# A change to a kernel

A Trainium2 kernel in raw Bass. Each change is traced through the code before it is run; then its result is given, and at the end why.

## The inputs

From the reference program:

~~~python
D_MODEL = 1024
BATCH = 1
SEQ = 512
DEPTH = 1
N_MEM = 256
XATTN_HEADS = 4
XATTN_HEAD_DIM = D_MODEL // XATTN_HEADS
D_FF = 2816
GLA_HEADS = 4
GLA_DK = 64
GLA_DV = 128
GLA_KEY_W = GLA_HEADS * GLA_DK
GLA_VAL_W = GLA_HEADS * GLA_DV
GATE_RANK = 16
GATE_TAU = 16.0
CHUNK = 64
CONV_W = 512
CONV_K = 3
D_MIX = GLA_VAL_W + CONV_W
EPS = 1e-6
IN_SPLITS = (GLA_KEY_W, GLA_KEY_W, GLA_VAL_W, GLA_VAL_W, GATE_RANK, GATE_RANK,
             CONV_W, CONV_W, CONV_W)
D_IN = sum(IN_SPLITS)
DEPTH_2 = 2
N_MIXERS = 2
N_META = 16
N_HEADS = 16
QK_NOPE_DIM = 64
QK_ROPE_DIM = 32
QK_HEAD_DIM = QK_NOPE_DIM + QK_ROPE_DIM
V_HEAD_DIM = 64
Q_LORA_RANK = 384
KV_LORA_RANK = 256
ROPE_THETA = 10000.0
Q_BLOCK = 128
POOL_WINDOWS = (2, 4, 8, 16)
N_POOL_GROUPS = len(POOL_WINDOWS)
POOL_GROUP_DIM = D_MODEL // N_POOL_GROUPS
CONV_WIDTH = 3
NORM_EPS = 1e-6
N_MLA_LAYERS = len(range(0, DEPTH_2, N_MIXERS))
N_POOL_LAYERS = DEPTH_2 - N_MLA_LAYERS
_drawn_inputs = setup_inputs
def setup_inputs(seed=0):
    out = dict(first_inputs(seed))
    for name, value in second_inputs(seed + 1).items():
        if name != "x":
            out[name + "_2"] = value
    return out
def setup_inputs(seed=0):
    import zlib
    import numpy as np
    out = dict(_drawn_inputs(seed))
    spreads = {}
    factors = {'ffn1_norm': 3.031,
     'gla_norm': 5.481,
     'conv_b': 3.444,
     'xattn_norm': 8.0,
     'mem_norm': 7.861,
     'ffn2_norm': 5.431,
     'ffn_conv_b_2': 5.291}
    for name, (base, spread) in spreads.items():
        noise = np.random.default_rng([zlib.crc32(name.encode()), seed]).standard_normal(out[name].shape)
        drawn = base * np.exp(spread * noise) if base else spread * noise
        out[name] = __import__('jax').numpy.asarray(drawn.astype(out[name].dtype))
    for name, factor in factors.items():
        out[name] = (out[name] * factor).astype(out[name].dtype)
    return out
~~~

## The kernel

This version passes the check below. Parts that the changes do not touch are left out, as marked.

~~~python
from contextlib import ExitStack
import numpy as np
import concourse.bass as bass
from concourse import mybir
F32 = mybir.dt.float32
F32R = mybir.dt.float32r
U32 = mybir.dt.uint32
ALU = mybir.AluOpType
ACT = mybir.ActivationFunctionType
AX = mybir.AxisListType
P = 128
D = 1024
KD = D // P
S1 = 512
META = 16
S2 = S1 + META
CW = S2 // 2
F = 2816
FT = F // P
PARTS = ((0, 8), (8, 8), (16, 6))
EPS = 1e-6
MEM = 256
# ... lines 23 to 25 left out
MH, NOPE, ROPE, VD = 16, 64, 32, 64
# ... lines 27 to 32 left out
C_ID, C_ONE, C_MF, C_MB, C_NEG, C_NEGM, C_DUP, C_ROPE, C_COR, C_RST = 0, 128, 256, 384, 512, 640, 656, 784, 1312, 1376
# ... lines 34 to 70 left out
class Signal:
    def __init__(self, sem):
        self.sem = sem
        self.order = {}
        self.done = 0
# ... lines 76 to 81 left out
    def inc(self, ins, key):
        self.done += 1
        assert self.order[key] == self.done, (key, self.done)
        ins.then_inc(self.sem, 1)
    def wait(self, eng, key):
        eng.wait_ge(self.sem, self.order[key])
# ... lines 88 to 99 left out
def program(nc, ctx, A, out):
    def sb(name, shape, dt=F32, scope=ctx):
        return scope.enter_context(nc.sbuf_tensor(name, shape, dt))
    def sem(name):
        return ctx.enter_context(nc.semaphore(name))
    X = sb("X", [P, KD, S2])
# ... lines 106 to 108 left out
    w_hi = sb("w_hi", [P, SPLIT, SLOT], F32R)
    w_lo = sb("w_lo", [P, SPLIT, SLOT], F32R)
    const = sb("const", [P, C_END])
    cols = sb("cols", [P, len(GROUP_ROWS), P])
    acc = sb("acc", [P, S2])
# ... lines 114 to 120 stand in the diff
    def column(name, index, tile, n=1):
        for g, group in enumerate(GROUP_ROWS):
            at = 0
            for nm, ix, rows in group:
                if nm == name and ix == index:
# ... lines 126 to 134 left out
    M = sb("M", [P, KD, S2], scope=ffn_scope)
# ... lines 136 to 177 left out
    m_ms = sb("m_ms", [P, MEM + 2], scope=xat)
    m_sd = sb("m_sd", [P, MEM + 2], scope=xat)
    m_rn = sb("m_rn", [P, MEM + 2], scope=xat)
    m_rt = sb("m_rt", [P, MEM + 2], scope=xat)
# ... lines 182 to 188 left out
    mla = ExitStack()
# ... lines 190 to 215 left out
    PS = [ctx.enter_context(nc.psum_tensor(f"PS{i}", [P, 2, 512], F32)) for i in range(4)]
# ... lines 217 to 220 left out
    unit_read = sem("unit_read")
    x_hi = sem("x_hi")
    x_lo = sem("x_lo")
    sq_done = sem("sq_done")
    acc_done = sem("acc_done")
    norm_sum = sem("norm_sum")
    norm_ms = sem("norm_ms")
    norm_sd = sem("norm_sd")
# ... lines 229 to 236 left out
    post_added = sem("post_added")
# ... lines 238 to 244 left out
    act_step = sem("act_step")
    pool_step = sem("pool_step")
    x_ready = Signal(sem("x_ready"))
# ... lines 248 to 250 left out
    act_mix = Signal(sem("act_mix"))
    dve_mix = Signal(sem("dve_mix"))
    pe_x = Signal(sem("pe_x"))
    act_x = Signal(sem("act_x"))
    dve_x = Signal(sem("dve_x"))
# ... lines 256 to 307 left out
    PHASE = {}
    def phase(name, segs):
        PHASE[name] = sum(4 * s.count if isinstance(s, Loop) else 1 for s in SEGS)
# ... lines 311 to 319 left out
    FLAT = []
# ... lines 321 to 326 left out
    NUNITS = len(FLAT)
# ... lines 328 to 383 left out
    def hi_to(act, n):
        while hi_next[0] <= min(n, NUNITS - 1):
            act_hi(act, hi_next[0], 0, FLAT[hi_next[0]])
            hi_next[0] += 1
    def psv(pair, blk):
        return PS[pair][:, 0, :] if blk == 1 else PS[pair][:, :, 0:CW]
# ... lines 390 to 395 left out
    def xt(m, blk):
        return X[:, m, META:S2] if blk == 1 else X[:, m, 0:S2]
    def hi(m, blk):
        return XHI[:, m, 0:width(blk)]
    def lo(m, blk):
        return XLO[:, m, 0:width(blk)]
    def pe_unit(pe, n, it, u, ahi, alo, outs, ready=None, cols0=0, signal=True, wait=True):
        if wait:
            if n >= 4 or not (isinstance(it, int) and it == 0):
                pe.wait_ge(unit_read, later(n, it, -3))
            pe.wait_ge(lo_done, later(n, it, 1))
        s = n % SPLIT
        for k in range(u.kt):
            if ready:
                ready(k)
            c0 = k * u.cols + cols0
            wh, wl = w_hi[:, s, c0:c0 + P], w_lo[:, s, c0:c0 + P]
            for ps, c, w in outs:
                nc.tensor.matmul(ps, wh, ahi(k)[:, c:c + w], start=(k == 0), stop=False)
            for ps, c, w in outs:
                nc.tensor.matmul(ps, wh, alo(k)[:, c:c + w], start=False, stop=False)
            for ps, c, w in outs:
                ins = nc.tensor.matmul(ps, wl, ahi(k)[:, c:c + w], start=False, stop=(k == u.kt - 1))
        if signal:
            ins.then_inc(unit_summed, 1)
    def outs_of(pair, blk):
        return [(PS[pair][:, c, 0:w], c0, w) for c, c0, w in chunks(blk)]
    def pe_norm(pe, s, pair, blk, source=acc, need=None):
        if need is None:
            pe.wait_ge(acc_done, KD * s + KD)
# ... lines 426 to 431 stand in the diff
            n[0] += 1
            ins.then_inc(sm, 1)
            eng.wait_ge(sm, n[0])
# ... lines 435 to 440 stand in the diff
    def act_loop(act, count, body):
        body(0)
        if count > 2:
            with act.Fori(1, count - 1) as it:
# ... lines 445 to 454 left out
    def first(it):
        return isinstance(it, int) and it == 0
    def act_split(act, d, m, j, blk, gain):
        nc.scalar.activation(hi(m, blk), xt(m, blk), ACT.Identity, scale=gain(m)).then_inc(x_hi, 1)
    def act_square(act, s, m, j, src, w):
        if not (static(m) and KD * s + m < 2):
            act.wait_ge(acc_done, m + (KD * s - 1))
        nc.scalar.activation(sq[:, j % 2, 0:w], src, ACT.Square).then_inc(sq_done, 1)
    def dve_split(dve, d, m, blk, gain):
        dve.wait_ge(x_hi, m + (KD * d + 1))
        nc.vector.scalar_tensor_tensor(lo(m, blk), xt(m, blk), gain(m), hi(m, blk).bitcast(F32), ALU.mult,
                                       ALU.subtract).then_inc(x_lo, 1)
    def dve_acc(dve, s, m, j, w):
        dve.wait_ge(sq_done, m + (KD * s + 1))
        if static(m) and m == 0:
            nc.vector.tensor_copy(acc[:, 0:w], sq[:, 0, 0:w]).then_inc(acc_done, 1)
        else:
            dve.wait_ge(acc_done, m + KD * s)
# ... lines 473 to 487 stand in the diff
        dve.wait_ge(norm_sd, s + 1)
        w += rc
        newton(link, rn[:, 0:w], ms[:, 0:w], rt[:, 0:w], sd[:, 0:w])
    def gain_of(name, index):
# ... lines 492 to 495 left out
    G_POST = [gain_of("norm_mix_post_2", i) for i in range(2)]
    G_FPRE = [gain_of("norm_ffn_pre_2", i) for i in range(2)]
    G_FPOST = [gain_of("norm_ffn_post_2", i) for i in range(2)]
    GROUP_SIZES = [sum(r for _, _, r in group) for group in GROUP_ROWS]
    def act_start(act):
# ... lines 501 to 511 left out
        for k in range(KD):
            x_ready.wait(act, ("x", k))
            act_split(act, D_FFN1, k, k, 1, G_FFN1)
            act_square(act, S_FFN1, k, k, xt(k, 1), S1)
    NDMA = sum(len(g) for g in GROUP_ROWS)
    def pe_start(pe):
# ... lines 518 to 528 left out
        for k in range(KD):
            pair = (k + 2) % 4
            if k == 2:
                pe.wait_ge(cols_ready, len(GROUP_ROWS))
            if k == 3:
                x_ready.wait(pe, "meta")
            if k >= 4:
                x_ready.wait(pe, ("x", k - 4))
            for t in range(S1 // P):
                ins = nc.tensor.transpose(PS[pair][:, 0, t * P:(t + 1) * P], x_in[:, t, k * P:(k + 1) * P], ident)
            turned.inc(ins, ("x", k))
        x_ready.wait(pe, ("x", KD - 1))
    def dve_start(dve):
# ... lines 542 to 545 left out
        turned.wait(dve, "meta")
        x_ready.inc(nc.vector.tensor_copy(X[:, :, 0:META], PS[1][:, 1, 0:KD * META].rearrange("p (k t) -> p k t", k=KD)),
                    "meta")
        for k in range(KD):
            turned.wait(dve, ("x", k))
# ... lines 551 to 575 stand in the diff
            def down(it, n=n, f0=f0):
                for j in range(4):
                    ready = None
                    if first(it) and j == 0:
                        ready = lambda k: pe.wait_ge(hid_lo, inv * FT + f0 + k + 1)
                    pe_unit(pe, n + j, it, FLAT[n + j], lambda k: h_hi[:, k, 0:width(blk)],
                            lambda k: h_lo[:, k, 0:width(blk)], outs_of((n + j) % 4, blk), ready)
            run_loop(pe, 2, down)
            n += KD
    def act_ffn(act, name, blk, inv, s, after):
        n = PHASE[name]
        w = width(blk)
        cb = (inv - 2) * FT
        for pi, (f0, nt) in enumerate(PARTS):
            count = nt // 2
            def look(it, n, j, count):
                if static(it):
                    if n + j + 2 + 4 * it < NUNITS:
                        act_hi(act, n + j + 2, it, FLAT[n + j + 2 + 4 * it])
                else:
                    act_hi(act, n + j + 2, it, FLAT[n + (j + 2) % 4])
            def up(it, n=n, pi=pi, f0=f0, count=count):
                for a in range(2):
                    g = (inv * FT + f0 + a) + 2 * it
                    look(it, n, 2 * a, count)
                    if first(it) and pi == 0 and a == 0:
                        act_sqrt(act, s, w)
                    act.wait_ge(unit_read, later(n, it, 2 * a + 1))
                    if blk == 2:
                        f = (f0 + a) + 2 * it
                        nc.scalar.activation(g_conv[:, :], g_buf[:, 2:], ACT.Identity, scale=tap(inv - 2, 2, f),
# ... lines 607 to 612 left out
                    if blk == 2:
                        act.wait_ge(unit_read, later(n, it, 2 * a + 2))
                        nc.scalar.activation(u_conv[:, :], u_buf[:, 2:], ACT.Identity, scale=tap(inv - 2, 2, f + FT),
# ... lines 616 to 620 left out
            def down(it, n=n, pi=pi):
                for j in range(4):
                    look(it, n, j, 2)
                    if pi == len(PARTS) - 1:
# ... lines 625 to 633 left out
    def dve_ffn(dve, link, name, blk, inv, s, after):
# ... lines 635 to 641 left out
        r = sv(rn[:, 0:w], blk)
        n_down = None
        for pi, (f0, nt) in enumerate(PARTS):
            def up(it, n=n, f0=f0):
                for a in range(2):
                    g = (inv * FT + f0 + a) + 2 * it
                    f = (f0 + a) + 2 * it
                    for b, (buf, cv_) in enumerate(((g_buf, g_conv), (u_buf, u_conv))):
                        m = n + 2 * a + b
                        dst = buf[:, 2:2 + w] if blk == 2 else buf[:, 0:w]
                        dve.wait_ge(unit_summed, later(m, it, 1))
                        nc.vector.tensor_tensor(sv(dst, blk), psv(m % 4, blk), r, ALU.mult).then_inc(unit_read, 1)
                        if blk == 2:
# ... lines 655 to 657 left out
                            nc.vector.scalar_tensor_tensor(cv_[:, :], buf[:, 1:1 + w], tap(inv - 2, 1, ft), cv_[:, :],
                                                           ALU.mult, ALU.add).then_inc(conv_mid, 1)
                            dve.wait_ge(conv_mid, ci)
                            nc.vector.scalar_tensor_tensor(cv_[:, :], buf[:, 0:w], tap(inv - 2, 0, ft), cv_[:, :],
                                                           ALU.mult, ALU.add).then_inc(conv_done, 1)
# ... lines 663 to 674 left out
            def down(it, n=n, pi=pi, n_down=n_down):
                for j in range(4):
                    m = j + 4 * it
                    dve.wait_ge(unit_summed, later(n, it, j + 1))
                    ps = psv((n + j) % 4, blk)
                    if pi:
                        dve.wait_ge(unit_read, later(n_down, it, j + 1))
                    if blk == 1:
                        nc.vector.scalar_tensor_tensor(xt(m, 1), ps, 0.5, xt(m, 1), ALU.mult, ALU.add).then_inc(unit_read, 1)
                    elif pi == 0:
                        nc.vector.tensor_copy(sv(M[:, m, :], 2), ps).then_inc(unit_read, 1)
                    else:
                        nc.vector.tensor_tensor(sv(M[:, m, :], 2), ps, sv(M[:, m, :], 2), ALU.add).then_inc(unit_read, 1)
                    if pi == len(PARTS) - 1:
                        after(m, j)
            run_loop(dve, 2, down)
            n_down = n
            n += KD
# ... lines 693 to 714 stand in the diff
            act.wait_ge(post_added, KD * i + k + 1)
# ... lines 716 to 723 stand in the diff
                                          X[:, k, META + t * P:META + (t + 1) * P], ident)
            turned.inc(ins, ("out", t))
    def dve_out(dve):
        for t in range(S1 // P):
# ... lines 728 to 732 left out
    act_mix.declare("abs", "exp", "ln", "eq", "es", "ek", *[("r", j) for j in range(4)], *[("ktc", i) for i in range(4)],
                    *[("tap", j) for j in range(4)],
                    ("osq", 0), ("osq", 1), ("osd", 0), ("osq", 2), ("osd", 1), ("osq", 3), ("osd", 2), ("osd", 3))
# ... lines 736 to 747 left out
    def pe_mixer(pe):
        n = PHASE["mix"]
        H, L = (lambda k: hi(k, 1)), (lambda k: lo(k, 1))
        def unit(j, ready=None):
            pe_unit(pe, n + j, 0, FLAT[n + j], H, L, outs_of((n + j) % 4, 1), ready)
        unit(0, lambda k: pe.wait_ge(x_lo, KD * D_MIX + k + 1))
        pr_ = (n + 3) % 4
        pe.wait_ge(unit_read, n)
        pe_norm(pe, S_MIX, pr_, 1)
        for t in range(4):
            ins = nc.tensor.matmul(PS[pr_][:, 1, t:t + 1], acc[:, t * P:(t + 1) * P], ones[:, 0:1], start=True, stop=True)
        ins.then_inc(norm_sum, 1)
# ... lines 760 to 769 left out
        act_mix.wait(pe, "abs")
# ... lines 771 to 792 left out
        for j in range(4):
            for jj in range(2 if j < 4 else 0):
                unit(13 + 2 * j + jj)
            if j == 0:
                act_mix.wait(pe, ("ktc", 3))
# ... lines 798 to 836 left out
        def output_norm(h):
            act_mix.wait(pe, ("osq", h))
            dve_mix.wait(pe, ("att", 2 if h < 2 else 3))
            pe_mix.inc(nc.tensor.matmul(SIDE[h], ones, osq[h], start=True, stop=True), ("osum", h))
# ... lines 841 to 852 left out
        for j in range(KD):
# ... lines 854 to 856 left out
            pe_unit_order(pe, m, H, L, 1, lambda at: pe.wait_ge(x_lo, KD * D_MIXO + at + 1) if j == 0 else None)
    def pe_unit_order(pe, n, ahi, alo, blk, ready):
        u = FLAT[n]
# ... lines 860 to 862 left out
        for at, k in enumerate(MIXO_ORDER):
            ready(at)
            wh, wl = w_hi[:, s, k * P:(k + 1) * P], w_lo[:, s, k * P:(k + 1) * P]
            for ps, c, w in outs_of(n % 4, blk):
                nc.tensor.matmul(ps, wh, ahi(k)[:, c:c + w], start=(at == 0), stop=False)
                nc.tensor.matmul(ps, wh, alo(k)[:, c:c + w], start=False, stop=False)
                ins = nc.tensor.matmul(ps, wl, ahi(k)[:, c:c + w], start=False, stop=(at == u.kt - 1))
        ins.then_inc(unit_summed, 1)
    osq = [o_sq[:, h % 2, :] for h in range(4)]
    def act_mixer(act):
        n = PHASE["mix"]
        hi_to(act, n + 2)
        dve_mix.wait(act, "gz")
        act.dma_start(gate_w[0:16, 0:256], A["gate_fwd_w"][0]).then_inc(small_in, 16)
        act.dma_start(gate_w[16:32, 256:512], A["gate_bwd_w"][0]).then_inc(small_in, 16)
# ... lines 878 to 884 stand in the diff
            link(nc.scalar.activation(t1[:, i, :], SIDE[i], ACT.Abs, bias=gb[i]))
        dve_mix.wait(act, ("min", 3))
        act_mix.inc(nc.scalar.activation(t1[:, 3, :], SIDE[3], ACT.Abs, bias=gb[3]), "abs")
        act_mix.wait(act, "abs")
        act_mix.inc(nc.scalar.activation(t1[:, :, :], t1[:, :, :], ACT.Exp, scale=-1.0), "exp")
        act_mix.wait(act, "exp")
        act_mix.inc(nc.scalar.activation(t1[:, :, :], t1[:, :, :], ACT.Ln, bias=1.0), "ln")
        hi_to(act, n + 5)
        dve_mix.wait(act, "scan")
        act_mix.inc(nc.scalar.activation(t3[:, :, :], t1[:, :, :], ACT.Exp, scale=1.0 / 16), "eq")
        hi_to(act, n + 6)
        dve_mix.wait(act, "diff")
        link(nc.scalar.activation(dec[:, :, :], tot[:, :, :], ACT.Exp, scale=1.0 / 16))
        act_mix.inc(nc.scalar.activation(t2[:, :, :], t2[:, :, :], ACT.Exp, scale=1.0 / 16), "es")
        act_mix.wait(act, "eq")
        act_mix.inc(nc.scalar.activation(t1[:, :, :], t1[:, :, :], ACT.Exp, scale=-1.0 / 16), "ek")
        hi_to(act, n + 10)
        for j in range(4):
            hi_to(act, n + 9 + j + 2)
            act.wait_ge(unit_read, n + 9 + j + 1)
            act_mix.inc(nc.scalar.activation(r_act[:, j, :], mtmp[:, j % 2, :], ACT.Silu), ("r", j))
        for i in range(4):
            pe_mix.wait(act, ("kt", i))
            act_mix.inc(nc.scalar.activation(kst_tok[:, i, :, :], SIDE[i].rearrange("p (t f) -> p t f", t=4), ACT.Copy),
                        ("ktc", i))
        hi_to(act, n + 18)
        for j in range(4):
            hi_to(act, n + 17 + j + 2)
            dve_mix.wait(act, ("u", j))
            act_mix.inc(nc.scalar.activation(cv[:, j, :], cu[:, j, 1:S1 + 1], ACT.Identity,
                                             scale=column("conv_w", (0, 1), j), bias=column("conv_b", 0, j)), ("tap", j))
# ... lines 916 to 918 left out
        for j in range(4):
            dve_mix.wait(act, ("c", j))
            nc.scalar.activation(hi(4 + j, 1), cv[:, j, :], ACT.Copy).then_inc(x_hi, 1)
        def square(h):
            pe_mix.wait(act, ("o", h))
# ... lines 924 to 930 stand in the diff
        square(0)
        square(1)
        root(0)
        split(0)
# ... lines 935 to 942 left out
        act.wait_ge(x_lo, KD * (D_MIXO + 1))
# ... lines 944 to 950 left out
    def dve_out_units(dve, n, s):
        for m in range(KD):
            dve.wait_ge(unit_summed, n + m + 1)
            nc.vector.tensor_tensor(xt(m, 1), PS[(n + m) % 4][:, 0, :], xt(m, 1), ALU.add).then_inc(unit_read, 1)
            dve_acc(dve, s, m, m, S1)
    def act_split_all(act, d, gain, n):
        act.wait_ge(unit_summed, n)
        for m in range(KD):
            act_split(act, d, m, m, 1, gain)
    def dve_split_all(dve, d, gain):
        for m in range(KD):
            dve_split(dve, d, m, 1, gain)
    def dve_mixer(dve, link):
        n = PHASE["mix"]
        R = rn[:, 0:S1]
# ... lines 966 to 972 left out
        dve_norm(dve, link, S_MIX, (n + 3) % 4, 1, rc=4)
# ... lines 974 to 978 left out
        for i in range(4):
            dve_mix.inc(nc.vector.tensor_scalar(t2[:, i, :], SIDE[i], column("gate_fwd_b" if i < 2 else "gate_bwd_b", 0, i % 2),
                                                0.0, ALU.add, ALU.min), ("min", i))
        for t in range(2):
            nc.vector.tensor_tensor(ks[:, t, :], summed(3 + t), R, ALU.mult).then_inc(unit_read, 1)
        act_mix.wait(dve, "ln")
# ... lines 985 to 999 left out
        act_mix.wait(dve, "eq")
# ... lines 1001 to 1004 left out
        act_mix.wait(dve, "es")
# ... lines 1006 to 1009 left out
        act_mix.wait(dve, "ek")
# ... lines 1011 to 1014 left out
        for t in range(4):
            nc.vector.tensor_scalar(v_tok[:, t, :], SIDE[t], rn[:, S1 + t:S1 + t + 1], None, ALU.mult).then_inc(unit_read, 1)
        for j in range(4):
            if j >= 2:
                act_mix.wait(dve, ("r", j - 2))
# ... lines 1020 to 1043 left out
        act_mix.wait(dve, ("r", 3))
# ... lines 1045 to 1053 left out
        for j in range(4):
            act_mix.wait(dve, ("tap", j))
# ... lines 1056 to 1080 left out
        def lower(h):
            src = o_gla[:, h % 2, :] if h < 4 else cv[:, h - 4, :]
            dve.wait_ge(x_hi, KD * D_MIXO + MIXO_ORDER.index(h) + 1)
            nc.vector.tensor_tensor(lo(h, 1), src, hi(h, 1).bitcast(F32), ALU.subtract).then_inc(x_lo, 1)
        def normed(h):
            pe_mix.wait(dve, ("osum", h))
            dve_mix.inc(nc.vector.tensor_scalar(ms[:, 0:S1], SIDE[h], 1.0 / GDV, EPS, ALU.mult, ALU.add), ("oms", h))
            act_mix.wait(dve, ("osd", h))
            newton(link, rn[:, 0:S1], ms[:, 0:S1], rt[:, 0:S1], sd[:, 0:S1])
            if h >= 2:
                dve.wait_ge(x_lo, KD * D_MIXO + MIXO_ORDER.index(h - 2) + 1)
# ... lines 1092 to 1114 left out
    def pe_xat(pe):
# ... lines 1116 to 1119 left out
        for k in range(KD):
            if k >= 4:
                act_x.wait(pe, ("msq", k - 4))
                dve_x.wait(pe, ("mlo", k - 4))
# ... lines 1124 to 1126 left out
        for j in range(KD):
            pe_unit(pe, n + j, 0, FLAT[n + j], MHI, MLO, [(PS[(n + j) % 4][:, 0, 0:MEM], 0, MEM)],
                    (lambda k: dve_x.wait(pe, ("mlo", k))) if j == 0 else None)
            if j == 0:
                dve_x.wait(pe, ("macc", KD - 1))
# ... lines 1132 to 1136 left out
        dve_x.wait(pe, "mrn")
# ... lines 1138 to 1152 left out
        pe.wait_ge(acc_done, KD * (S_XAT + 1))
        pe_norm(pe, S_XAT, (n + 3) % 4, 1).then_inc(norm_sum, 1)
        for j in range(KD):
            if j == 3:
                pe.wait_ge(norm_ms, S_XAT + 1)
            pe_unit(pe, n + j, 0, FLAT[n + j], H, L, outs_of((n + j) % 4, 1),
                    (lambda k: pe.wait_ge(x_lo, KD * D_XAT + k + 1)) if j == 0 else None)
        n += KD
        pe.wait_ge(unit_read, n)
        def score(i):
            h, t = i // 4, i % 4
            if i >= 3:
                act_x.wait(pe, ("p", i - 3))
# ... lines 1166 to 1169 left out
        def turn(i):
            dve_x.wait(pe, ("pn", i))
            if i:
                act_x.wait(pe, ("tc", i - 1))
# ... lines 1174 to 1176 left out
        def values(h):
            act_x.wait(pe, ("tc", 4 * h + 3))
            if h >= 2:
                pe.wait_ge(x_lo, KD * D_XATO + 2 * (h - 2) + 2)
# ... lines 1181 to 1194 left out
        pe.wait_ge(x_lo, KD * (D_XATO + 1))
        for j in range(KD):
            pe_unit(pe, n + j, 0, FLAT[n + j], H, L, outs_of((n + j) % 4, 1))
    def act_xat(act):
        n = PHASE["xat"]
        for k in range(KD):
            pe_x.wait(act, ("mt", k))
            act_x.inc(nc.scalar.activation(m_hi[:, k, :], SIDE[k % 4][:, 0:MEM], ACT.Identity, scale=G_MEM(k)), ("mhi", k))
            if k >= 2:
                dve_x.wait(act, ("macc", k - 2))
            act_x.inc(nc.scalar.activation(m_sq[:, k % 2, :], SIDE[k % 4][:, 0:MEM], ACT.Square), ("msq", k))
# ... lines 1206 to 1212 stand in the diff
            hi_to(act, n + j + 2)
        n += 2 * KD
        act_sqrt(act, S_XAT, S1)
        for j in range(KD):
            hi_to(act, n + j + 2)
        n += KD
        def probs(i):
            dve_x.wait(act, ("max", i))
            if i >= 3:
                pe_x.wait(act, ("t", i - 3))
            act_x.inc(nc.scalar.activation(xp[:, i % 3, :], XS[i % 3], ACT.Exp, bias=xst[:, i, 0:1],
                                           accum_out=xst[:, i, 1:2]), ("p", i))
        def turned_copy(i):
# ... lines 1226 to 1229 left out
            act_x.inc(nc.scalar.activation(xpt[:, h % 2, :, t * P:(t + 1) * P], XT.rearrange("p (m q) -> p m q", m=2),
                                           ACT.Copy), ("tc", i))
        def upper(h):
            pe_x.wait(act, ("pv", h))
            for dt in range(2):
                nc.scalar.activation(hi(2 * h + dt, 1), PS[2 + h % 2][:, dt, :], ACT.Copy).then_inc(x_hi, 1)
# ... lines 1236 to 1246 left out
    def dve_xat(dve, link):
        n = PHASE["xat"]
        for k in range(KD):
            act_x.wait(dve, ("msq", k))
            dve_x.inc(nc.vector.scalar_tensor_tensor(m_lo[:, k, :], SIDE[k % 4][:, 0:MEM], G_MEM(k), m_hi[:, k, :].bitcast(F32),
                                                     ALU.mult, ALU.subtract), ("mlo", k))
            if k == 0:
                dve_x.inc(nc.vector.tensor_copy(m_acc[:, :], m_sq[:, 0, :]), ("macc", k))
            else:
                dve_x.wait(dve, ("macc", k - 1))
                dve_x.inc(nc.vector.tensor_tensor(m_acc[:, :], m_acc[:, :], m_sq[:, k % 2, :], ALU.add), ("macc", k))
# ... lines 1258 to 1267 stand in the diff
            dve.wait_ge(unit_summed, n + j + 1)
            nc.vector.tensor_tensor(xk[:, j, :], PS[(n + j) % 4][:, 0, 0:MEM], m_rn[:, 0:MEM], ALU.mult).then_inc(unit_read, 1)
        for hf in range(2):
            dve.wait_ge(unit_summed, n + KD + 4 * hf + 4)
            for t in range(2):
                for c in range(2):
                    nc.vector.tensor_scalar(xv[:, t, hf * 512 + c * 256:hf * 512 + (c + 1) * 256],
                                            SIDE[2 * hf + t][:, c * 256:(c + 1) * 256], m_rn[:, MEM + t:MEM + t + 1], None,
                                            ALU.mult).then_inc(unit_read, 1)
        n += 2 * KD
        dve_norm(dve, link, S_XAT, (n + 3) % 4, 1)
        for j in range(KD):
            dve.wait_ge(unit_summed, n + j + 1)
            nc.vector.scalar_tensor_tensor(xq[:, j, :], PS[(n + j) % 4][:, 0, :], float(XHD ** -0.5), rn[:, 0:S1], ALU.mult,
                                           ALU.mult).then_inc(unit_read, 1)
        n += KD
        def maximum(i):
            pe_x.wait(dve, ("s", i))
            dve_x.inc(nc.vector.tensor_reduce(xst[:, i, 0:1], XS[i % 3], AX.X, ALU.max, negate=True), ("max", i))
        def scaled(i):
            act_x.wait(dve, ("p", i))
            link(nc.vector.reciprocal(xst[:, i, 2:3], xst[:, i, 1:2]))
            dve_x.inc(nc.vector.tensor_scalar(xp[:, i % 3, :], xp[:, i % 3, :], xst[:, i, 2:3], None, ALU.mult), ("pn", i))
        def lower(h):
            for dt in range(2):
                dve.wait_ge(x_hi, KD * D_XATO + 2 * h + dt + 1)
                nc.vector.tensor_tensor(lo(2 * h + dt, 1), PS[2 + h % 2][:, dt, :], hi(2 * h + dt, 1).bitcast(F32),
                                        ALU.subtract).then_inc(x_lo, 1)
# ... lines 1296 to 1305 left out
    def pe_fin(pe):
        n = PHASE["ffn2"] + 68
        pe.wait_ge(unit_read, n)
        pe_norm(pe, S_FIN, n % 4, 1).then_inc(norm_sum, 1)
    def act_fin(act):
        act_sqrt(act, S_FIN, S1)
        for k in range(KD):
            x_ready.wait(act, ("fin", k))
            act_split(act, D_MLA, k, k, 2, G_PRE[0])
            act_square(act, S_MLA, k, k, X[:, k, :], S2)
    def dve_fin(dve, link):
        dve_norm(dve, link, S_FIN, (PHASE["ffn2"] + 68) % 4, 1)
        for k in range(KD + 1):
            if k < KD:
                x_ready.inc(nc.vector.scalar_tensor_tensor(xt(k, 1), xt(k, 1), G_FIN(k), rn[:, 0:S1], ALU.mult, ALU.mult),
# ... lines 1321 to 1327 stand in the diff
    TOK0 = {j: max(META + P * (j - 1), 0) for j in range(5)}
    OFF = {}
    for j in ITEMS:
        OFF[j] = sum(KEYS[i] for i in ITEMS[:ITEMS.index(j)])
    PLACE = {3: PS[1][:, 0, 0:400], 0: PS[1][:, 0, 400:416], 2: PS[1][:, 1, 0:272], 1: PS[1][:, 1, 272:416]}
# ... lines 1333 to 1340 left out
        for x, it in enumerate(items):
# ... lines 1342 to 1350 left out
        for x, it in enumerate(items):
# ... lines 1352 to 1360 left out
        for x, it in enumerate(items):
# ... lines 1362 to 1374 left out
        if t < 3:
            return cq_hi[:, t, :], cq_lo[:, t, :], column("mla_q_norm_2", 0, t), acc, t
        return ckv_hi[:, t - 3, :], ckv_lo[:, t - 3, :], column("mla_kv_norm_2", 0, t - 3), r_kv, t - 3
    def two(ap):
# ... lines 1379 to 1392 stand in the diff
        for pair, src in ((0, acc), (1, r_kv)):
            for ps, c, w in outs_of(pair, 2):
                nc.tensor.matmul(ps, ones, src[:, c:c + w], start=True, stop=True)
        for j in range(5):
            ins = nc.tensor.matmul(PS[2][:, 0, j:j + 1], r_kv[:, TOK0[j]:TOK0[j] + P], ones[:, 0:1], start=True, stop=True)
        pe_m.inc(ins, "sums")
        dve_m.wait(pe, "kr")
        for ps, c, w in outs_of(3, 2):
            ins = nc.tensor.matmul(ps, const[NOPE:, C_DUP:C_DUP + P], q4[NOPE:, 1, c:c + w], start=True, stop=True)
# ... lines 1402 to 1409 left out
        for j in range(KD):
            pe_unit(pe, n + j, 0, FLAT[n + j], lambda k: hi(k, 2), lambda k: lo(k, 2), outs_of((n + j) % 4, 2))
    def pe_pair(pe, p, n):
        last = 2 * p - 1
        if p:
            for j in ITEMS:
                act_m.wait(pe, ("p", last, j))
# ... lines 1417 to 1419 left out
        for k in range(2):
            for w, x, st, sp_ in ((wh, ckv_hi, k == 0, False), (wh, ckv_lo, False, False), (wl, ckv_hi, False, k == 1)):
                for ps, c, cw in outs_of(0, 2):
                    nc.tensor.matmul(ps, w[:, k, :], x[:, k, c:c + cw], start=st, stop=sp_)
        for j in range(5):
            dst = PS[1][:, 1, 0:P] if j == 0 else PS[1][:, 0, (j - 1) * P:j * P]
            for k in range(2):
                for w, x, st, sp_ in ((wh, ckv_hi, k == 0, False), (wl, ckv_hi, False, False), (wh, ckv_lo, False, k == 1)):
                    ins = nc.tensor.matmul(dst, x[:, k, TOK0[j]:TOK0[j] + P], w[:, 2 + k, :], start=st, stop=sp_)
        ins.then_inc(unit_summed, 1)
        n += 1
        if p:
            act_m.wait(pe, ("tc", last, ITEMS[-1]))
            dve_m.wait(pe, ("ol", last, 1))
        pe.wait_ge(lo_done, n + 1)
        s = n % SPLIT
        for a in range(2):
            for k in range(3):
                c0 = (2 * k + a) * P
                h, l = w_hi[:, s, c0:c0 + P], w_lo[:, s, c0:c0 + P]
                for w, x, st, sp_ in ((h, cq_hi, k == 0, False), (h, cq_lo, False, False), (l, cq_hi, False, k == 2)):
                    for ps, c, cw in outs_of(2 + a, 2):
                        ins = nc.tensor.matmul(ps, w, x[:, k, c:c + cw], start=st, stop=sp_)
# ... lines 1443 to 1446 left out
        def score(h, j):
# ... lines 1448 to 1452 left out
            if j == 4:
                for c in range(2):
                    nc.tensor.matmul(PS[0][:, c, 0:CW], q, k4[:, slot, c * CW:(c + 1) * CW], start=True, stop=(c == 0))
                dst, m0 = PS[0][:, 1, CW - P:CW], const[:, C_NEG:C_NEG + P]
            else:
                nc.tensor.matmul(PLACE[j], q, k4[:, slot, 0:KEYS[j]], start=True, stop=False)
                dst = PLACE[j] if j == 0 else PLACE[j][:, KEYS[j] - P:KEYS[j]]
# ... lines 1460 to 1471 left out
        def values(x):
# ... lines 1473 to 1476 left out
            dst = PS[3][p0:p0 + VD, 1, 0:P] if j == 4 else PS[3][p0:p0 + VD, 0, TOK0[j]:TOK0[j] + nq]
# ... lines 1478 to 1556 left out
    def dve_mla(dve, link):
# ... lines 1558 to 1603 left out
        for m in range(KD):
            dve.wait_ge(unit_summed, n + m + 1)
            nc.vector.tensor_copy(two(M[:, m, :]), psv((n + m) % 4, 2)).then_inc(unit_read, 1)
            dve_acc(dve, S_MLAP, m, m, S2)
    def dve_pair(dve, link, p, n):
# ... lines 1609 to 1621 left out
        def maximum(x):
            h, j = items[x]
            pe_m.wait(dve, ("s", h, group_of(j)[-1]))
            dve_m.inc(nc.vector.tensor_reduce(mst[:, h, j, 0:1], scores_of(j), AX.XY if j == 4 else AX.X, ALU.max, negate=True),
                      ("max", h, j))
        def scaled(x):
            h, j = items[x]
            act_m.wait(dve, ("p", h, j))
            link(nc.vector.reciprocal(mst[:, h, j, 2:3], mst[:, h, j, 1:2]))
# ... lines 1631 to 1650 left out
    def pool_out(eng, m):
        if m % 2:
            eng.wait_ge(unit_read, PHASE["pool"] + m // 2 + 1)
        else:
            pool_evac.wait(eng, m)
# ... lines 1656 to 1662 stand in the diff
            for k in range(2):
                pe.wait_ge(x_lo, KD * D_POOL + 2 * g + k + 1)
            for mt in range(2):
                m = 2 * g + mt
                if m >= 4:
                    pool_out(pe, m - 4)
                elif m == 0:
                    pe.wait_ge(norm_ms, S_POOL + 1)
                for k in range(2):
                    c0 = k * 256 + mt * P
                    wh, wl = w_hi[:, s, c0:c0 + P], w_lo[:, s, c0:c0 + P]
                    for w, x, st, sp_ in ((wh, hi, k == 0, False), (wh, lo, False, False), (wl, hi, False, k == 1)):
                        for ps, c, cw in outs_of(m % 4, 2):
                            ins = nc.tensor.matmul(ps, w, x(2 * g + k, 2)[:, c:c + cw], start=st, stop=sp_)
            ins.then_inc(unit_summed, 1)
    def act_pool(act):
        n = PHASE["pool"]
        for g in range(4):
            pool_mixed.wait(act, g)
            for k in range(2):
                nc.scalar.activation(hi(2 * g + k, 2), mixed[:, 2 * g + k, :], ACT.Copy).then_inc(x_hi, 1)
        for g in range(4):
            hi_to(act, n + g + 2)
            for mt in range(2):
                m = 2 * g + mt
                pool_out(act, m)
                act_square(act, S_POOLP, m, m, M[:, m, :], S2)
# ... lines 1690 to 1696 stand in the diff
            a = pa[:, 2 * g:2 * g + 2, :]
            src, span, turn = a, 1, 0
            while span < win:
                dst = (pb, pc)[turn]
                lo_ = 2 * span - 1
                link(nc.vector.tensor_tensor(dst[:, :, lo_:], src[:, :, lo_:], src[:, :, lo_ - span:S2 + 16 - span], ALU.add))
                src, span, turn = dst, 2 * span, 1 - turn
# ... lines 1704 to 1709 left out
            for k in (2 * g, 2 * g + 1):
                dve.wait_ge(x_hi, KD * D_POOL + k + 1)
                nc.vector.tensor_tensor(lo(k, 2), mixed[:, k, :], hi(k, 2).bitcast(F32), ALU.subtract).then_inc(x_lo, 1)
        for g in range(4):
            dve.wait_ge(unit_summed, n + g + 1)
            for mt in range(2):
                m = 2 * g + mt
                ins = nc.vector.tensor_scalar(two(M[:, m, :]), psv(m % 4, 2), column("pool_scale_2", 0, m), None, ALU.mult)
# ... lines 1718 to 1721 left out
            for mt in range(2):
                dve_acc(dve, S_POOLP, 2 * g + mt, mt, S2)
# ... lines 1724 to 1735 left out
    def _(pool):
        after = {PHASE[name] + 1: i for i, name in enumerate(("cffn0", "pool", "cffn1"))}
# ... lines 1738 to 1745 left out
    def _(act):
        act_start(act)
        act_ffn(act, "ffn1", 1, 0, S_FFN1, lambda m, j: (act_split(act, D_MIX, m, j, 1, G_MIX),
# ... lines 1749 to 1754 left out
        act_post(act, 0, S_MLAP, S_CF0, D_CF0, G_FPRE[0])
        act_ffn(act, "cffn0", 2, 2, S_CF0, lambda m, j: act_square(act, S_CF0P, m, j, M[:, m, :], S2))
        act_post(act, 1, S_CF0P, S_POOL)
        act_sqrt(act, S_POOL, S2)
        act_pool(act)
        act_post(act, 2, S_POOLP, S_CF1, D_CF1, G_FPRE[1])
        act_ffn(act, "cffn1", 2, 3, S_CF1, lambda m, j: act_square(act, S_CF1P, m, j, M[:, m, :], S2))
        act_post(act, 3, S_CF1P)
    @block.tensor
# ... lines 1764 to 1788 stand in the diff
        dve_start(dve)
        dve_ffn(dve, link, "ffn1", 1, 0, S_FFN1, lambda m, j: (dve_split(dve, D_MIX, m, 1, G_MIX),
                                                               dve_acc(dve, S_MIX, m, j, S1)))
        dve_mixer(dve, link)
        dve_xat(dve, link)
# ... lines 1794 to 1804 stand in the diff
INPUTS = ("x", "mem", "ffn1_norm", "ffn1_w_gate", "ffn1_w_up", "ffn1_w_down", "mix_norm", "w_in", "gate_fwd_w", "gate_fwd_b",
          "gate_bwd_w", "gate_bwd_b", "gla_norm", "conv_w", "conv_b", "w_out", "xattn_norm", "mem_norm", "xattn_w_q",
          "xattn_w_kv", "xattn_w_o", "ffn2_norm", "ffn2_w_gate", "ffn2_w_up", "ffn2_w_down", "final_norm", "meta_tokens_2",
          "norm_mix_pre_2", "norm_mix_post_2", "norm_ffn_pre_2", "norm_ffn_post_2", "mla_w_dqkv_2", "mla_q_norm_2", "mla_w_uq_2",
# ... lines 1809 to 1823 left out
~~~

## The check

Each version is built for the chip and then run in the instruction-level simulator with its race detector on. The run must end, and the outputs must be finite and agree with the reference within bounds. A version can fail by a data race, a semaphore race, a deadlock, NaN or inf, wrong values, a read of memory that it has not written, or a refusal by the build. The simulator fills memory that was never written with NaN and refuses most reads of bytes that still belong to an earlier tile.

## Change 1, to the kernel above

~~~diff
--- before.py
+++ after.py
@@ -114,7 +114,7 @@
     sq = sb("sq", [P, 2, S2])
     ms = sb("ms", [P, S2 + 8])
     rn = sb("rn", [P, S2 + 8])
-    post_t = sb("post_t", [P, 2, S2 + 8])
+    post_t = sb("post_t", [P, 3, S2 + 8])
     rt, sd = post_t[:, 0, :], post_t[:, 1, :]
     ident = const[:, C_ID:C_ID + P]
     ones = const[:, C_ONE:C_ONE + P]
@@ -426,6 +426,21 @@
         for ps, c, w in outs_of(pair, blk):
             ins = nc.tensor.matmul(ps, ones, source[:, c:c + w], start=True, stop=True)
         return ins
+    def pe_square(pe, s, pair, blk, k):
+        pe.wait_ge(sq_done, KD * s + k + 1)
+        for ps, c, w in outs_of(pair, blk):
+            ins = nc.tensor.matmul(ps, ones, sq[:, k % 2, c:c + w], start=(k == 0), stop=(k == KD - 1))
+        ins.then_inc(acc_done, 1)
+    def pe_first_unit(pe, n, s, d, blk, free):
+        pair = (n + 3) % 4
+        if free:
+            pe.wait_ge(unit_read, free)
+        def ready(k):
+            if k:
+                pe_square(pe, s, pair, blk, k - 1)
+            pe.wait_ge(x_lo, KD * d + k + 1)
+        pe_unit(pe, n, 0, FLAT[n], lambda k: hi(k, blk), lambda k: lo(k, blk), outs_of(n % 4, blk), ready)
+        pe_square(pe, s, pair, blk, KD - 1)
     def step_link(eng, sm):
         n = [0]
         def link(ins):
@@ -435,6 +450,7 @@
         return link
     block = ctx.enter_context(nc.Block())
     S_FFN1, S_MIX, S_XAT, S_FFN2, S_FIN, S_MLA, S_MLAP, S_CF0, S_CF0P, S_POOL, S_POOLP, S_CF1, S_CF1P = range(13)
+    PE_SUMMED = (S_FFN1, S_MLA, S_CF0, S_POOL, S_CF1)
     D_FFN1, D_MIX, D_MIXO, D_XAT, D_XATO, D_FFN2, D_MLA, D_CF0, D_POOL, D_CF1 = range(10)
     turned.declare("cols", "meta", *[("x", k) for k in range(KD)], *[("out", t) for t in range(4)])
     x_ready.declare("meta", *[("x", k) for k in range(KD)], *[("fin", k) for k in range(KD)])
@@ -473,15 +489,25 @@
             nc.vector.tensor_tensor(acc[:, 0:w], acc[:, 0:w], sq[:, j % 2, 0:w], ALU.add).then_inc(acc_done, 1)
     def act_sqrt(act, s, w):
         act.wait_ge(norm_ms, s + 1)
-        nc.scalar.activation(sd[:, 0:w], ms[:, 0:w], ACT.Sqrt).then_inc(norm_sd, 1)
-    def newton(link, r, v, t, s):
-        link(nc.vector.reciprocal(r, s))
-        link(nc.vector.tensor_tensor(t, r, r, ALU.mult))
+        act_rsqrt(act, sd[:, 0:w], ms[:, 0:w]).then_inc(norm_sd, 1)
+    act_steps = [0]
+    def act_link(act, ins):
+        act_steps[0] += 1
+        ins.then_inc(act_step, 1)
+        act.wait_ge(act_step, act_steps[0])
+    def act_rsqrt(act, dst, v):
+        act_link(act, nc.scalar.activation(dst, v, ACT.Ln))
+        return nc.scalar.activation(dst, dst, ACT.Exp, scale=-0.5)
+    def newton(link, r, v, t, s, last=None):
+        link(nc.vector.tensor_tensor(t, s, s, ALU.mult))
         link(nc.vector.scalar_tensor_tensor(t, t, -0.5, v, ALU.mult, ALU.mult))
-        link(nc.vector.scalar_tensor_tensor(r, t, 1.5, r, ALU.add, ALU.mult))
+        (last or link)(nc.vector.scalar_tensor_tensor(r, t, 1.5, s, ALU.add, ALU.mult))
     def dve_norm(dve, link, s, pair, blk, rc=0):
         w = width(blk)
-        dve.wait_ge(norm_sum, s + 1)
+        if s in PE_SUMMED:
+            dve.wait_ge(acc_done, KD * (s + 1))
+        else:
+            dve.wait_ge(norm_sum, len([x for x in range(s + 1) if x not in PE_SUMMED]))
         if rc:
             link(nc.vector.tensor_scalar(ms[:, w:w + rc], PS[pair][:, 1, 0:rc], 1.0 / D, EPS, ALU.mult, ALU.add))
         nc.vector.tensor_scalar(sv(ms[:, 0:w], blk), psv(pair, blk), 1.0 / D, EPS, ALU.mult, ALU.add).then_inc(norm_ms, 1)
@@ -551,25 +577,26 @@
             x_ready.inc(nc.vector.tensor_copy(xt(k, 1), PS[(k + 2) % 4][:, 0, :]), ("x", k))
             if k:
                 dve_split(dve, D_FFN1, k - 1, 1, G_FFN1)
-                dve_acc(dve, S_FFN1, k - 1, k - 1, S1)
         dve_split(dve, D_FFN1, KD - 1, 1, G_FFN1)
-        dve_acc(dve, S_FFN1, KD - 1, KD - 1, S1)
     def pe_ffn(pe, name, blk, inv, s, d):
         n = PHASE[name]
         n0 = n
         for pi, (f0, nt) in enumerate(PARTS):
             def up(it, n=n, pi=pi):
                 for j in range(4):
+                    begin = first(it) and pi == 0
+                    if begin and j == 0 and s in PE_SUMMED:
+                        pe_first_unit(pe, n, s, d, blk, n)
+                        continue
                     ready = None
-                    if first(it) and pi == 0 and j == 0:
+                    if begin and j == 0:
                         ready = lambda k: pe.wait_ge(x_lo, KD * d + k + 1)
-                    if first(it) and pi == 0 and j == 3:
+                    if begin and j == 3:
                         pe.wait_ge(norm_ms, s + 1)
                     pe_unit(pe, n + j, it, FLAT[n + j], lambda k: hi(k, blk), lambda k: lo(k, blk),
                             outs_of((n + j) % 4, blk), ready)
-                    if first(it) and pi == 0 and j == 0:
-                        if n:
-                            pe.wait_ge(unit_read, n)
+                    if begin and j == 0:
+                        pe.wait_ge(unit_read, n)
                         pe_norm(pe, s, (n + 3) % 4, blk).then_inc(norm_sum, 1)
             run_loop(pe, nt // 2, up)
             n += 2 * nt
@@ -693,22 +720,20 @@
     def pe_post(pe, s, n):
         pe.wait_ge(unit_read, n)
         pe_norm(pe, s, n % 4, 2).then_inc(norm_sum, 1)
-    def dve_post(dve, link, i, s, n, gain, s_next=None, d_next=None, g_next=None):
+    def dve_post(dve, link, i, s, n, gain, d_next=None, g_next=None):
         dve_norm(dve, link, s, n % 4, 2)
-        for k in range(KD + 1):
+        for k in range(KD + 2):
             if k < KD:
-                if k >= 2:
-                    dve.wait_ge(post_added, KD * i + k - 1)
-                nc.vector.scalar_tensor_tensor(post_t[:, k % 2, 0:S2], M[:, k, :], gain(k), rn[:, 0:S2], ALU.mult,
+                if k >= 3:
+                    dve.wait_ge(post_added, KD * i + k - 2)
+                nc.vector.scalar_tensor_tensor(post_t[:, k % 3, 0:S2], M[:, k, :], gain(k), rn[:, 0:S2], ALU.mult,
                                                ALU.mult).then_inc(post_scaled, 1)
-            if k and s_next is not None:
-                if d_next is not None:
-                    dve_split(dve, d_next, k - 1, 2, g_next)
-                dve_acc(dve, s_next, k - 1, k - 1, S2)
+            if k >= 2 and d_next is not None:
+                dve_split(dve, d_next, k - 2, 2, g_next)
     def pool_post(pool, i):
         for k in range(KD):
             pool.wait_ge(post_scaled, KD * i + k + 1)
-            nc.gpsimd.tensor_tensor(X[:, k, :], X[:, k, :], post_t[:, k % 2, 0:S2], ALU.add).then_inc(post_added, 1)
+            nc.gpsimd.tensor_tensor(X[:, k, :], X[:, k, :], post_t[:, k % 3, 0:S2], ALU.add).then_inc(post_added, 1)
     def act_post(act, i, s, s_next=None, d_next=None, g_next=None):
         act_sqrt(act, s, S2)
         for k in range(KD if s_next is not None else 0):
@@ -716,8 +741,8 @@
             if d_next is not None:
                 act_split(act, d_next, k, k, 2, g_next)
             act_square(act, s_next, k, k, X[:, k, :], S2)
-    def pe_out(pe, need):
-        need(pe)
+    def pe_out(pe):
+        pe.wait_ge(post_added, 4 * KD)
         for t in range(S1 // P):
             for k in range(KD):
                 ins = nc.tensor.transpose(PS[t][:, k // 4, (k % 4) * P:(k % 4 + 1) * P],
@@ -878,7 +903,7 @@
         act_sqrt(act, S_MIX, S1 + 4)
         hi_to(act, n + 4)
         pe_mix.wait(act, "lg")
-        link = step_link(act, act_step)
+        link = lambda ins: act_link(act, ins)
         gb = [column("gate_fwd_b" if i < 2 else "gate_bwd_b", 0, i % 2) for i in range(4)]
         for i in range(3):
             dve_mix.wait(act, ("min", i))
@@ -924,7 +949,7 @@
             act_mix.inc(nc.scalar.activation(osq[h], PS[h][:, 0, :], ACT.Square), ("osq", h))
         def root(h):
             dve_mix.wait(act, ("oms", h))
-            act_mix.inc(nc.scalar.activation(sd[:, 0:S1], ms[:, 0:S1], ACT.Sqrt), ("osd", h))
+            act_mix.inc(act_rsqrt(act, sd[:, 0:S1], ms[:, 0:S1]), ("osd", h))
         def split(h):
             dve_mix.wait(act, ("y", h))
             nc.scalar.activation(hi(h, 1), o_gla[:, h % 2, :], ACT.Copy).then_inc(x_hi, 1)
@@ -1206,7 +1231,7 @@
         hi_to(act, n + 2)
         pe_x.wait(act, "msum")
         dve_x.wait(act, "mms")
-        act_x.inc(nc.scalar.activation(m_sd[:, :], m_ms[:, :], ACT.Sqrt), "msd")
+        act_x.inc(act_rsqrt(act, m_sd[:, :], m_ms[:, :]), "msd")
         hi_to(act, n + 3)
         act_split_all(act, D_XAT, G_XAT, n)
         for j in range(2, 2 * KD):
@@ -1258,10 +1283,7 @@
         pe_x.wait(dve, "msum")
         dve_x.inc(nc.vector.tensor_scalar(m_ms[:, :], SIDE[3][:, 0:MEM + 2], 1.0 / D, EPS, ALU.mult, ALU.add), "mms")
         act_x.wait(dve, "msd")
-        link(nc.vector.reciprocal(m_rn[:, :], m_sd[:, :]))
-        link(nc.vector.tensor_tensor(m_rt[:, :], m_rn[:, :], m_rn[:, :], ALU.mult))
-        link(nc.vector.scalar_tensor_tensor(m_rt[:, :], m_rt[:, :], -0.5, m_ms[:, :], ALU.mult, ALU.mult))
-        dve_x.inc(nc.vector.scalar_tensor_tensor(m_rn[:, :], m_rt[:, :], 1.5, m_rn[:, :], ALU.add, ALU.mult), "mrn")
+        newton(link, m_rn[:, :], m_ms[:, :], m_rt[:, :], m_sd[:, :], lambda ins: dve_x.inc(ins, "mrn"))
         dve_x.wait(dve, "mrn")
         dve_split_all(dve, D_XAT, G_XAT)
         for j in range(KD):
@@ -1321,7 +1343,6 @@
                             ("fin", k))
             if k:
                 dve_split(dve, D_MLA, k - 1, 2, G_PRE[0])
-                dve_acc(dve, S_MLA, k - 1, k - 1, S2)
     ITEMS = (4, 3, 0, 2, 1)
     KEYS = {j: META + P * j for j in range(5)}
     QROW = {j: max(META + P * (j - 1), 0) for j in range(5)}
@@ -1379,14 +1400,11 @@
         return ap.rearrange("p (c w) -> p c w", c=2)
     def pe_mla(pe):
         n = PHASE["mla"]
-        for j in range(6):
+        pe_first_unit(pe, n, S_MLA, D_MLA, 2, n)
+        for j in range(1, 6):
             if j == 3:
                 pe.wait_ge(norm_ms, S_MLA + 1)
-            pe_unit(pe, n + j, 0, FLAT[n + j], lambda k: hi(k, 2), lambda k: lo(k, 2), outs_of((n + j) % 4, 2),
-                    (lambda k: pe.wait_ge(x_lo, KD * D_MLA + k + 1)) if j == 0 else None)
-            if j == 0:
-                pe.wait_ge(unit_read, n)
-                pe_norm(pe, S_MLA, (n + 3) % 4, 2).then_inc(norm_sum, 1)
+            pe_unit(pe, n + j, 0, FLAT[n + j], lambda k: hi(k, 2), lambda k: lo(k, 2), outs_of((n + j) % 4, 2))
         n += 6
         pe.wait_ge(unit_read, n)
         dve_m.wait(pe, ("cacc", 4))
@@ -1656,7 +1674,8 @@
     def pe_pool(pe):
         n = PHASE["pool"]
         pe.wait_ge(unit_read, n)
-        pe_norm(pe, S_POOL, n % 4, 2).then_inc(norm_sum, 1)
+        for k in range(KD):
+            pe_square(pe, S_POOL, (n + 3) % 4, 2, k)
         for g in range(4):
             pe.wait_ge(lo_done, n + g + 1)
             s = (n + g) % SPLIT
@@ -1690,7 +1709,7 @@
     def dve_pool(dve, link):
         n = PHASE["pool"]
         link(nc.vector.memset(pa[:, :, 0:16], 0.0))
-        dve_norm(dve, link, S_POOL, n % 4, 2)
+        dve_norm(dve, link, S_POOL, (n + 3) % 4, 2)
         for g, win in enumerate(WINDOWS):
             for k in (2 * g, 2 * g + 1):
                 link(nc.vector.scalar_tensor_tensor(pa[:, k, 16:], X[:, k, :], G_PRE[1](k), rn[:, 0:S2], ALU.mult, ALU.mult))
@@ -1764,25 +1783,19 @@
     def _(pe):
         pe_start(pe)
         pe_ffn(pe, "ffn1", 1, 0, S_FFN1, D_FFN1)
-        done = lambda pe: pe.wait_ge(unit_read, NUNITS)
         pe_mixer(pe)
         pe_xat(pe)
         pe_ffn(pe, "ffn2", 1, 1, S_FFN2, D_FFN2)
         pe_fin(pe)
-        done = lambda pe: x_ready.wait(pe, ("fin", KD - 1))
         pe_mla(pe)
         pe_post(pe, S_MLAP, PHASE["mla"] + 30)
-        done = lambda pe: pe.wait_ge(post_added, KD)
         pe_ffn(pe, "cffn0", 2, 2, S_CF0, D_CF0)
         pe_post(pe, S_CF0P, PHASE["cffn0"] + 68)
-        done = lambda pe: pe.wait_ge(post_added, 2 * KD)
         pe_pool(pe)
         pe_post(pe, S_POOLP, PHASE["pool"] + 4)
-        done = lambda pe: pe.wait_ge(post_added, 3 * KD)
         pe_ffn(pe, "cffn1", 2, 3, S_CF1, D_CF1)
         pe_post(pe, S_CF1P, PHASE["cffn1"] + 68)
-        done = lambda pe: pe.wait_ge(post_added, 4 * KD)
-        pe_out(pe, done)
+        pe_out(pe)
     @block.vector
     def _(dve):
         link = step_link(dve, dve_step)
@@ -1794,11 +1807,11 @@
         dve_ffn(dve, link, "ffn2", 1, 1, S_FFN2, lambda m, j: dve_acc(dve, S_FIN, m, j, S1))
         dve_fin(dve, link)
         dve_mla(dve, link)
-        dve_post(dve, link, 0, S_MLAP, PHASE["mla"] + 30, G_POST[0], S_CF0, D_CF0, G_FPRE[0])
+        dve_post(dve, link, 0, S_MLAP, PHASE["mla"] + 30, G_POST[0], D_CF0, G_FPRE[0])
         dve_ffn(dve, link, "cffn0", 2, 2, S_CF0, lambda m, j: dve_acc(dve, S_CF0P, m, j, S2))
-        dve_post(dve, link, 1, S_CF0P, PHASE["cffn0"] + 68, G_FPOST[0], S_POOL)
+        dve_post(dve, link, 1, S_CF0P, PHASE["cffn0"] + 68, G_FPOST[0])
         dve_pool(dve, link)
-        dve_post(dve, link, 2, S_POOLP, PHASE["pool"] + 4, G_POST[1], S_CF1, D_CF1, G_FPRE[1])
+        dve_post(dve, link, 2, S_POOLP, PHASE["pool"] + 4, G_POST[1], D_CF1, G_FPRE[1])
         dve_ffn(dve, link, "cffn1", 2, 3, S_CF1, lambda m, j: dve_acc(dve, S_CF1P, m, j, S2))
         dve_post(dve, link, 3, S_CF1P, PHASE["cffn1"] + 68, G_FPOST[1])
         dve_out(dve)
~~~

### Trace

1. The diff, hunk by hunk.
   - `post_t` grows from 2 to 3 slots of 536 fp32 (+2144 bytes per partition).
   - `pe_square` and `pe_first_unit` are new: PE reads `sq`, writes PSUM pair `(n + 3) % 4` and increments `acc_done`.
   - `PE_SUMMED` names five norms.
   - `act_sqrt` becomes Ln plus Exp, with `act_step` between. `newton` starts from `s` and loses its reciprocal. `dve_norm` waits on `acc_done`, or on a renumbered `norm_sum`.
   - `dve_start` loses both `dve_acc` calls. `pe_ffn` calls `pe_first_unit` for PE-summed norms.
   - `dve_post`/`pool_post` rotate three slots, and `dve_post` loses `dve_acc`. `pe_out` takes a fixed wait.
   - The mixer link, `root`, the "msd" line and the "mrn" chain use the new helpers.
   - `dve_fin` loses `dve_acc`. `pe_mla`, `pe_pool` and `dve_pool` move to pair `(n + 3) % 4`. The callers follow.

2. `post_t`. `rt, sd` remain slots 0 and 1. In `dve_post`, k=3 waits `post_added >= KD*i + 1`, so Pool has finished slot 0; k=4 waits for 2 and slot 1; k=7 waits for 5, and Pool step 4 held slot 1. The wait matches the reuse distance of three. Pool reads `k % 3` after `post_scaled >= KD*i + k + 1`. Closed.

3. Legality of `pe_square`. It multiplies fp32 `ones` by fp32 `sq[:, k % 2, c:c + w]`, the kind of operands `pe_norm` used with `acc`. For blk 1 one bank gets 512 columns; for blk 2 two banks of the pair get 264 each. The unit itself uses pair `n % 4`, three pairs away, so its `start` clears other banks. The Trainium skill's PSUM page says that a first matmul's clear covers only its own 2 KiB bank in the quadrants written, so interleaving the two groups does not break either sum. Closed.

4. Do two engines raising `acc_done` collide? FFN1 (0 to 8) is now raised by PE. DVE's first increment for S_MIX follows `dve.wait_ge(acc_done, KD * (s + 1))` in `dve_norm`, that is 8. PE's first increment for S_MLA is the 41st, and `pe_norm` for S_FIN waited for 40. S_MLAP, S_CF0P and S_POOLP each end in a `pe_post` whose `pe_norm` waits for the full eight before PE adds more. The handovers are ordered.

5. `norm_sum` renumbering. With the PE-summed norms removed, S_MIX waits for 1, S_XAT 2, S_FFN2 3, S_FIN 4, S_MLAP 5, S_CF0P 6, S_POOLP 7, S_CF1P 8. PE increments once for each in that order. Closed.

6. Rsqrt. Ln of a positive mean square writes `sd`, `act_link` waits for it, and Exp with scale -0.5 gives an approximate inverse root. `newton` forms s², times -0.5·v, plus 1.5, times s, which is the Newton step. No name lacks a writer.

7. Start-up, which changes who frees `sq`. Does the new owner of `acc_done` run early enough for ACT? ACT in `act_start` does, for each k, `x_ready.wait(act, ("x", k))`, `act_split` (one `x_hi`), then `act_square`. That last has `act.wait_ge(acc_done, m + (KD * s - 1))` unless `KD * s + m < 2`. With s=0:
   - k=0: split, `x_hi` 1; square without wait.
   - k=1: split, `x_hi` 2; square without wait.
   - k=2: split, `x_hi` 3; square waits `acc_done >= 1`.

8. Who gives `acc_done` 1? Before the change, `dve_acc` at DVE trip k=1. Both calls are deleted in `dve_start`. The remaining source is `pe_square(pe, s, pair, blk, 0)`, reached in `ready(1)` of `pe_first_unit`, which `pe_ffn` "ffn1" calls. PE's program is `pe_start(pe)` and then `pe_ffn`. `pe_start` ends, outside its loop, in `x_ready.wait(pe, ("x", KD - 1))`, so PE reaches no `pe_square` until DVE has published x 7.

9. Can DVE publish x 7? Its loop by hand:
   - k=0: copies x 0.
   - k=1: copies x 1, then `dve_split(0)` waits `x_hi >= 1`, met.
   - k=2: copies x 2, split 1 needs 2, met.
   - k=3: copies x 3, split 2 needs 3, met by ACT's k=2 split.
   - k=4: copies x 4, split 3 waits `x_hi >= m + 1`, that is 4.
   
   `x_hi` 4 is ACT's k=3 split, behind the k=2 square in ACT's own stream. ACT waits there for `acc_done >= 1`. DVE therefore never copies x 5, x 6 or x 7.

10. The cycle: ACT (square 2, `acc_done` 1) waits on PE's first `pe_square`; PE waits on `("x", 7)`; DVE waits at split 3 on `x_hi` 4; that comes from ACT. Does another path break it? The omitted lines of `pe_start` and `act_start` precede these loops and the diff does not touch them, while `pe_square` is new and called only in the hunks printed. ScalarE's queue is strict FIFO by the Trainium skill's PSUM page, so split 3 cannot pass square 2. The cycle does not depend on timing: two `sq` slots let ACT run only two squares ahead.

11. Are later phases similar? In `dve_fin`, PE goes from `pe_fin` to `pe_mla` without awaiting `("fin", 7)`, so `pe_square` 0 follows split 1 and frees ACT. In `act_post`, PE likewise goes straight to the unit after `pe_post`. For the pool norm, PE waits `unit_read` for the previous phase, already given. These flow; only the start-up has the closing wait.

12. Weighing. PSUM pairs, slot rotation and counts hold. The start-up cycle is met in the first phase on every schedule, before any output exists. Forecast: the kernel hangs with ACT, PE and DVE waiting on one another.

Verdict before the run: it deadlocks (chance of passing: 4 in 100).

### Result

The version deadlocked.

~~~text
DeadlockException: Deadlock detected!
simulate(): machine quiescent with 30 timeline(s) still parked — deadlock:
  core 0 I-1193: parked on SemWait { wait: SyncWait { sync_type: semaphore, id: 104, ant_name: Some("hi_done"), wait_mode: sem_ge_imm, wait_value: Some(3), wait_reg: None }, receive_overhead_ns: 35 }
  core 0 I-17772: parked on SemWait { wait: SyncWait { sync_type: semaphore, id: 108, ant_name: Some("x_hi"), wait_mode: sem_ge_imm, wait_value: Some(4), wait_reg: None }, receive_overhead_ns: 7 }
  core 0 I-21455: parked on SemWait { wait: SyncWait { sync_type: semaphore, id: 105, ant_name: Some("lo_done"), wait_mode: sem_ge_reg, wait_value: None, wait_reg: Some("SP_tmp_82") }, receive_overhead_ns: 0 }
[cut]
~~~

## Trying a fix

Steps 7 to 10 found this: the message's `x_hi` wait for 4 is DVE's split 3 in `dve_start`. The printed `hi_done` wait for 3 is likely a follower. A repair must let x 7 arrive before any split needs a square's slot; PE's closing wait guards PSUM and must stay.

~~~diff
--- before.py
+++ after.py
@@ -576,7 +576,6 @@
             turned.wait(dve, ("x", k))
             x_ready.inc(nc.vector.tensor_copy(xt(k, 1), PS[(k + 2) % 4][:, 0, :]), ("x", k))
-            if k:
-                dve_split(dve, D_FFN1, k - 1, 1, G_FFN1)
-        dve_split(dve, D_FFN1, KD - 1, 1, G_FFN1)
+        for k in range(KD):
+            dve_split(dve, D_FFN1, k, 1, G_FFN1)
     def pe_ffn(pe, name, blk, inv, s, d):
         n = PHASE[name]
~~~

All eight copies now depend only on the transposes, and those only on earlier copies. PE passes its closing wait, split 0 gives `x_lo` 1, and `pe_square` 0 frees ACT's square 2. Counts and key order stay. The remaining risk is a fault behind the hang, likely in left-out MLA lines: `newton` now expects an inverse root in its last argument, so a root left there would give wrong values. Chance of passing: 82 in 100.

The patched version passed the check.

The run confirms the cure in the simulator; the patched version was not run on a chip. It gives up the interleaving of DVE's splits with its copies at start-up. By reading alone, running ACT's eight splits before its squares would open the loop too; this was not run.

"those only on earlier copies" is too strong: `pe_start` also waits for `cols_ready` before the transposes of k=2. "A repair must let x 7 arrive" names one way only: `pe_square` 0, 1 and 2, if PE reached them before its closing wait, in a free bank, would open the loop as well. "must stay" is false for the patched version: `x_lo` 1 now follows every copy, and PE waits for it before its first unit's matmuls. "last argument" is `s`, the fifth. On the guess at left-out MLA lines, the patched run reported no fault, which does not show that no root is left there.

## Why change 1 failed

The deciding rule comes from the code: each stream runs in order and the waits close a loop. Before the change `dve_acc` stood between the splits, so DVE freed the `sq` slots itself and needed no step of PE beyond `pe_start`'s transposes. The printed messages show only DVE's wait in this loop; those of ACT and PE are read from the code. The Trainium skill's hang page lists unsatisfiable waits as a cause of hangs, so a chip would hang too (not run).

The trace in hindsight. The forecast of a deadlock was right, and steps 7 to 10 decided it.

Step 11's "`pe_square` 0 follows split 1" is false in step 9's numbering: `ready(0)` waits for split 0, and `ready(1)` calls `pe_square` 0 before its wait for split 1.

Step 1's "`pe_mla`, `pe_pool` and `dve_pool` move to pair `(n + 3) % 4`" is false for `pe_mla`, which already used `(n + 3) % 4`.

Step 10 rested partly on left-out lines of `pe_start` and `act_start`; the result bears it out. All five PE-summed norms, FFN1's and those of step 11, remain in the patched version, which passed in the simulator. The runs showed no second fault.

To carry over. When an accumulation that frees a two-slot buffer moves to another engine, check that this engine reaches every release that the last item of the loop that fills the buffer depends on without first waiting for that item, or that this item can arrive without those releases.
